# A change to a kernel

A Trainium2 kernel in raw Bass. Each change is traced through the code before it is run; then its result is given, and at the end why.

## The inputs

From the reference program:

~~~python
D_MODEL = 2048
BATCH = 1
SEQ = 256
DEPTH = 1
HEAD_DIM = 128
N_MIX_HEADS = D_MODEL // HEAD_DIM
A_HEADS = N_MIX_HEADS // 4
B_HEADS = (N_MIX_HEADS - A_HEADS) // 2
C_HEADS = N_MIX_HEADS - A_HEADS - B_HEADS
A_DK = HEAD_DIM
A_DV = HEAD_DIM
A_W = A_HEADS * A_DK
B_W = B_HEADS * HEAD_DIM
C_W = C_HEADS * HEAD_DIM
MIX_W = A_W + B_W + C_W
IN_SPLITS = [A_W, A_W, A_W, A_W, B_W, B_W, B_W, B_HEADS, C_W, C_W, C_W]
IN_COLS = sum(IN_SPLITS)
A_CHUNK = 64
B_Q_BLOCK = 128
C_BLOCK = 256
C_TOPK = 3
C_Q_BLOCK = 64
D_FF = 5632
CONV_W = 3
PLE_DIM = 256
EPS = 1e-6
TINY = 1e-30
NEG = -1e30
MIX_WIDTH = D_MODEL
BLOCK = 128
SWA_HEADS = 16
SWA_KV_HEADS = 2
SWA_HEAD_DIM = 64
SWA_GROUP = SWA_HEADS // SWA_KV_HEADS
WINDOW = 128
REL_BUCKETS = 32
REL_MAX_DIST = 128
MLA_HEADS = 8
MLA_Q_RANK = 384
MLA_KV_RANK = 128
MLA_NOPE_DIM = 128
MLA_ROPE_DIM = 64
MLA_V_DIM = 128
MLA_QK_DIM = MLA_NOPE_DIM + MLA_ROPE_DIM
ROPE_THETA = 10000.0
D_FF_2 = 4 * D_MODEL
OFF_SWA_Q = 0
def setup_inputs(seed=0):
    out = dict(first_inputs(seed))
    for name, value in second_inputs(seed + 1).items():
        if name != "x":
            out[name + "_2"] = value
    return out
def setup_inputs(seed=0):
    import zlib
    import numpy as np
    out = dict(_drawn_inputs(seed))
    spreads = {}
    factors = {'attn_norm': 3.946,
     'fox_bf': 4.395,
     'hgrn_onorm': 8.0,
     'fox_qnorm': 8.0,
     'fox_knorm': 8.0,
     'moba_qnorm': 8.0,
     'moba_knorm': 8.0,
     'ffn_norm': 4.233,
     'conv_b': 8.0,
     'ple_norm': 64.0,
     'b_mod_2': 5.096,
     'attn_norm_g_2': 8.0,
     'swa_sinks_2': 200.0,
     'rel_bias_2': 12.301,
     'mla_q_norm_g_2': 31.587,
     'mla_kv_norm_g_2': 38.469,
     'mlp_norm_g_2': 22.836,
     'final_norm_g_2': 21.845}
    for name, (base, spread) in spreads.items():
        noise = np.random.default_rng([zlib.crc32(name.encode()), seed]).standard_normal(out[name].shape)
        drawn = base * np.exp(spread * noise) if base else spread * noise
        out[name] = __import__('jax').numpy.asarray(drawn.astype(out[name].dtype))
    for name, factor in factors.items():
        out[name] = (out[name] * factor).astype(out[name].dtype)
    return out
~~~

## The kernel

This version passes the check below. Parts that the changes do not touch are left out, as marked.

~~~python
from contextlib import ExitStack
import numpy as np
import concourse.bass as bass
from concourse import mybir
F32 = mybir.dt.float32
F32R = mybir.dt.float32r
ACT = mybir.ActivationFunctionType
ALU = mybir.AluOpType
AX = mybir.AxisListType
P = 128
T = 256
DM = 2048
KB = DM // P
EPS = 1e-6
TINY = 1e-30
NEG = -1e30
HD = 128
A_H, B_H, C_H = 4, 6, 6
D_FF = 5632
D_FF2 = 8192
SWA_H, SWA_D, SWA_KV = 16, 64, 2
MLA_H, MLA_N, MLA_R = 8, 128, 64
MLA_QR, MLA_KVR = 384, 128
REL = 32
LVL = [1, 2, 4, 8, 16, 32, 64]
LN_SPLIT = 2.0 ** -40
SLOPES = [float(np.float32(2.0) ** np.float32(-8.0 * (i + 1) / C_H)) for i in range(C_H)]
CH = 8
# ... lines 29 to 31 left out
U_A, U_B, U_C = 16, 19, 18
U_OUT = 8
U_FFN1 = 3 * D_FF // P
U_PLEP, U_PLEG = 2, 16
U_IN2 = 16
U_UQ, U_UKV = 3, 2
U_FFN2 = 2 * D_FF2 // P
UNITS = U_A + U_B + U_C + 2 * U_OUT + U_FFN1 + U_PLEP + U_PLEG + U_IN2 + U_UQ + U_UKV + 2 * U_OUT + U_FFN2
RAW = 4
HS = 4
LOOK = 3
NMOD = 2 * 6 * KB
MOD_SLOTS = 2
COLS = {}
# ... lines 46 to 52 left out
def stages(*names):
    return {n: i + 1 for i, n in enumerate(names)}
class Counts:
    def __init__(self, eng, **start):
        self.eng, self.n, self.i, self.per = eng, dict(start), None, {}
    def val(self, name, value):
        step = self.per.get(name, 0)
        return value + self.i * step if step else value
    def loop(self, times, body, **per):
        before = dict(self.n)
# ... lines 63 to 66 left out
        assert all(up[k] == per.get(k, 0) for k in up), (up, per)
# ... lines 68 to 78 stand in the diff
        base = [16512]
        def at(name, shape, off_kb, dt=F32):
            return nc.alloc_sbuf_tensor_at(name, shape, dt, offset=base[0] + int(off_kb * 1024))
# ... lines 82 to 86 left out
        modraw = at("modraw", [P, MOD_SLOTS, 1024], 64)
        cb = at("cb", [P, 2048], 72)
        tbias = at("tbias", [P, SWA_H, T], 64)
        x = at("x", [P, KB, T], 80)
        xs = at("xs", [P, KB, 2, T], 96, F32R)
# ... lines 92 to 98 stand in the diff
        ones = at("ones", [P, P], 181.5)
# ... lines 100 to 102 left out
        mod = at("mod", [P, 6 * KB], 185.75)
        modt = at("modt", [P, 3 * CH], 186.125)
        modp = at("modp", [P, NMOD], 186.25)
        gmod = at("gmod", [P, 2 * KB], 187)
# ... lines 107 to 111 left out
        sq = at("sq", [P, 2, 4, T], T0)
        rstd = at("rstd", [P, T], T0 + 9)
# ... lines 114 to 120 left out
        kq = at("kq", [P, A_H, T], T0 + 4)
        atd = at("atd", [P, 2, 512], T0 + 8)
        at01 = at("at01", [P, 512], T0 + 12)
        vtok = at("vtok", [P, 2, 512], T0 + 14)
# ... lines 125 to 134 left out
        cossin = at("cossin", [P, 2, T], T0 + 17)
        perm = at("perm", [P, P], T0 + 19)
        rtmp = at("rtmp", [P, 2, T], T0 + 3)
        relb = at("relb", [REL + 1, SWA_H], T0)
        oneh = at("oneh", [REL + 1, 384], T0 + 8.5)
        rrow = at("rrow", [SWA_H, 384], T0 + 10)
# ... lines 141 to 145 left out
        cv = at("cv", [P, 2, T], 166.25)
# ... lines 147 to 153 stand in the diff
        s_modl = [sem(f"mod_loaded{i}") for i in range(MOD_SLOTS)]
        s_modu, s_mod = sem("mod_used"), sem("mod_ready")
# ... lines 156 to 158 left out
        s_crow, s_cw, s_cb = map(sem, ("c_silu_ready", "c_silu_written", "c_spread"))
        s_x = [sem(f"x_loaded{g}") for g in range(4)]
        s_w0, s_const = sem("first_half_loaded"), sem("constants_loaded")
        s_hc, s_scl, s_tap = sem("low_half_copied"), sem("block_scaled"), sem("last_tap_ready")
        s_ones = sem("ones_ready")
# ... lines 164 to 166 left out
        s_ha, s_hv, s_hp = map(sem, ("hgrn_act", "hgrn_dve", "hgrn_pe"))
# ... lines 168 to 174 left out
        s_rl, s_rp, s_rr, s_rw, s_rb = map(sem, (
            "rel_loaded", "rel_rows_psum", "rel_rows_sbuf", "rel_rows_written", "bias_loaded"))
# ... lines 177 to 181 left out
        cols = lambda name: par[:, COLS[name][0]:COLS[name][0] + COLS[name][1]]
        col = lambda name, k=0: par[:, COLS[name][0] + k:COLS[name][0] + k + 1]
# ... lines 184 to 195 left out
        J_FOX, J_MOBA, J_SWA, J_MLA = 0, B_H, B_H + C_H, B_H + C_H + SWA_H
        J_END = J_MLA + MLA_H
        N_ATTN, N_FFN, N_PLE, N_ATTN2, N_MLP2, N_FINAL = range(6)
        XS = {}
# ... lines 200 to 217 left out
        XPAIR = [xs[:, k, :, :] for k in range(KB)]
# ... lines 219 to 221 left out
        SCALED = {"B": U_A, "C": U_A + U_B, "out": U_A + U_B + U_C,
                  "pleg": U_A + U_B + U_C + 2 * (D_FF // P)}
        hpairs = lambda buf, n=CH: [hs[:, buf, j, :, :] for j in range(n)]
        GAIN_XS = {N_ATTN: "attn", N_FFN: "ffn", N_PLE: "ple", N_ATTN2: "attn2", N_MLP2: "mlp2"}
# ... lines 226 to 232 stand in the diff
        IN2_HALVES = 2 * (U_IN2 + U_UQ + U_UKV)
        MLA_J = 5
        SQ_EIGHT, SQ_QUAD, SQ_PLE = 5, 3, 10
        SUM_EIGHT, SUM_QUAD, SUM_PLE = (9, 13), (7,), (14, 22, 30)
# ... lines 237 to 242 stand in the diff
        mla_steps = lambda i: share(MLA_H + JOB_LAG, i, MLA_J, 2 * U_OUT)
        qt = lambda t: slice(t * P, (t + 1) * P)
        into = lambda j, n: strip[:, 2 * B_H - 1 - j:2 * B_H - 1 - j + n]
        spread = lambda j, n: ident[0:n, j:j + 1].to_broadcast([n, P])
        part = lambda t: slice(P * t, P * (2 * t + 1))
# ... lines 248 to 265 left out
        def swa_job(h):
# ... lines 267 to 273 stand in the diff
            r = slice(MLA_R * (h % 2), MLA_R * (h % 2) + MLA_R)
            return dict(scores=lambda t: [(sec[:, QN + h, qt(t)], sec[:, KN + h, 0:keys(t)]),
                                          (sec[r, QR + h // 2, qt(t)], sec[r, KR, 0:keys(t)])],
                        bias=causal, scale=(MLA_N + MLA_R) ** -0.5, slope=None, sink=None,
# ... lines 278 to 310 left out
        def _(pool):
            pool.dma_start(crow[:, :], a["c"]).then_inc(s_c, 16)
            pool.wait_ge(s_raw[1], 16)
            for n in range(MOD_SLOTS):
                pool.dma_start(modraw[:, n, :], a["wmod"][n, :, :]).then_inc(s_modl[n], 16)
            pool.wait_ge(s_crow, 1)
# ... lines 317 to 323 stand in the diff
                                   a["wmod"][bass.ds(i * MOD_SLOTS + (MOD_SLOTS + n), 1), :, :]
                                   .rearrange("a p n -> p a n")).then_inc(s_modl[n], 16)
            pool.wait_ge(s_xs, XS["attn2"] + 16)
# ... lines 327 to 338 stand in the diff
        def _(pe):
            c = Counts(pe, h=0, b=0, hp=0)
            def unit(kind, src, xwait=None, between=None, joined=False):
# ... lines 342 to 371 left out
            def square_sums(n, g):
                pe.wait_ge(s_sqs, 4 * n + g + 1)
                nc.tensor.matmul(PS[4][:, 0:T], ones[:, :], sqs[:, g, :], start=g == 0, stop=g == 3).then_inc(s_ssq, 1)
# ... lines 375 to 402 left out
            def job_step(j0, make, n, j):
# ... lines 404 to 422 left out
                if 0 <= j - 2 < n:
# ... lines 424 to 427 left out
# ... lines 428 to 441 stand in the diff
                        qs = (kq[:, h, qt(t if lv < 128 else 1)] if lv else sec[:, S1 + h, qt(t)])
# ... lines 443 to 452 stand in the diff
                                                    ident[:, :])
# ... lines 454 to 460 stand in the diff
                        nc.tensor.matmul(o[:, q:q + P], vtok[:, 0, hc], atd[:, 0, hc], start=True, stop=True)
# ... lines 462 to 479 stand in the diff
                if 0 <= i - FOX_V < B_H // 2:
                    pe.wait_ge(s_scl, SCALED["C"])
# ... lines 482 to 499 left out
            def eights(name, between, n):
                for u in range(U_OUT):
                    unit("eight", XPAIR[0:8], XS[name] if u == 0 else None, lambda q: between(2 * u + q))
                for u in range(U_OUT):
                    unit("eight", XPAIR[8:16], XS[name] + 8 if u == 0 else None,
                         lambda q: early_sums(n, 2 * u + q, SUM_EIGHT))
            eights("mix", moba, N_FFN)
            def down(buf):
                c.n["hp"] += CH
                pe.wait_ge(s_h, c.val("hp", c.n["hp"]))
                for _ in range(KB // 2):
                    unit("eight", hpairs(buf))
# ... lines 512 to 518 stand in the diff
# ... lines 519 to 597 left out
            ups(XPAIR, name="mlp2")
# ... lines 599 to 609 left out
        def _(act):
# ... lines 611 to 625 left out
            def step(after=None, between=None, first=None, late=None):
                for q in range(2):
                    if first and q == 0:
                        first()
                    rnd(c.n["h"] + LOOK)
                    c.n["h"] += 1
                    if after and q == 0:
                        after()
                    if late and q == 1:
                        late()
                    if between:
                        between(q)
# ... lines 638 to 646 stand in the diff
            low_half_a = lambda: half_copy(tk_a)
# ... lines 648 to 666 left out
            def root(n):
                act.wait_ge(s_ssq, 4 * n + 4)
                nc.scalar.activation(RSTD[n][:, :], PS[4][:, 0:T], ACT.Sqrt, scale=1.0 / DM, bias=col("eps")).then_inc(s_rms, 1)
# ... lines 670 to 730 left out
            def entry(i):
                if i < 2:
                    squares(N_ATTN, 2 + i)
# ... lines 734 to 783 stand in the diff
                    act.wait_ge(s_hv, HV["done"])
                    act.wait_ge(s_scl, SCALED["C"])
# ... lines 786 to 833 left out
# ... lines 834 to 842 stand in the diff
                                     bias=cvp[:, 4 * j + 3:4 * j + 4]).then_inc(s_tap, 1)
            def gelu(j):
                c.n["g"] += 1
                act.wait_ge(s_conv, c.val("g", c.n["g"]))
                nc.scalar.activation(gel[:, j, :], cv[:, j % 2, :], ACT.Gelu_apprx_tanh).then_inc(s_gel, 1)
            def h_hi(buf, j):
                c.n["y"] += 1
# ... lines 850 to 864 stand in the diff
                         late=last if j == n - 1 else None if j else late)
            def hi_p():
                act.wait_ge(s_p, 16)
                for k in range(2):
                    nc.scalar.activation(XP[k][:, 0, :], pin[:, k, :], ACT.Copy).then_inc(s_yh, 1)
# ... lines 870 to 955 left out
            def mla(i):
                if i < MLA_H // 2:
                    v_copy(7, i)
# ... lines 959 to 964 stand in the diff
                    step((lambda: h_hi(buf, j - 1)) if j else first)
# ... lines 966 to 981 left out
        def _(dve):
            c = Counts(dve, h=0, b=0, c=0, m=0, g=0, y=0, l=0, t=0)
            def link(*ins):
                for i in ins:
                    i.then_inc(s_dch, 1)
                c.n["c"] += len(ins)
                dve.wait_ge(s_dch, c.val("c", c.n["c"]))
# ... lines 989 to 993 left out
            def half(before=None, after=None):
                if before:
                    dve.wait_ge(s_used, c.val("h", c.n["h"]))
                    before()
                sub(c.n["h"] + LOOK)
                if after:
                    after()
                c.n["h"] += 1
# ... lines 1002 to 1007 left out
            def take(dst):
                nc.vector.tensor_reduce(dst, bank()[:, :].rearrange("p (a t) -> p t a", a=2), AX.X, ALU.add
# ... lines 1010 to 1016 stand in the diff
                nc.vector.tensor_tensor(dst, tmp, by[:, :], ALU.mult).then_inc(s_scl, 1)
# ... lines 1018 to 1036 left out
            def mods(n, where=None):
                dst = modp if where is None else modt
                for j in range(n):
                    m = c.n["m"]
                    v = 16 * (m // 2 + 1)
                    dve.wait_ge(s_modl[m % 2], v + c.i * (8 * c.per["m"]) if c.per else v)
                    o = m if where is None else where + j
                    nc.vector.tensor_tensor_reduce(out=modraw[:, m % 2, :], in0=modraw[:, m % 2, :],
                                                   in1=cb[:, (m % 2) * 1024:(m % 2 + 1) * 1024],
# ... lines 1046 to 1055 stand in the diff
                def second(i):
                    if into_next and i:
                        lo_x(into_next, [i - 1])
                    early_adds(n, i, SQ_EIGHT + 1, 4)
                    mods(nmod * (i % 2))
                for part in range(2):
                    if part:
                        dve.wait_ge(s_oe, jobs_done)
                    for k in range(8 * part, 8 * part + 8):
                        lo(XS[name], k, mix[:, k, :])
                    for i in range(2 * U_OUT):
                        half((lambda: add_blocks([i - 1], gate)) if i else None,
                             after=lambda: (second(i) if part else between(i)))
                    tail(lambda: add_blocks([KB - 1], gate))
                if into_next:
                    lo_x(into_next, [KB - 1])
                square_adds(n, 3)
# ... lines 1073 to 1130 left out
                            m = nc.vector.scalar_tensor_tensor(prob[:, J % 3, part(t)], s, d["scale"], b, ALU.mult, ALU.add)
                        else:
                            m = nc.vector.scalar_tensor_tensor(prob[:, J % 3, part(t)], b, d["slope"], s, ALU.mult, ALU.add)
# ... lines 1134 to 1140 left out
                        m = nc.vector.tensor_scalar(stat(J, 0), stat(J, 3), d["sink"], -1.0, ALU.max, ALU.mult)
# ... lines 1142 to 1162 left out
            def entry(i):
                if i < 3:
                    square_adds(N_ATTN, i)
                if i == 2:
                    square_adds(N_ATTN, 3)
                if i == 3:
                    dve.wait_ge(s_cact, 1)
# ... lines 1170 to 1187 stand in the diff
                if lv < 64:
# ... lines 1189 to 1191 left out
                nc.vector.tensor_tensor(left(kq[:, :, :], lv), end, left(b, lv), ALU.subtract).then_inc(s_hv, 1)
# ... lines 1193 to 1203 left out
            def right(v, m):
# ... lines 1205 to 1212 stand in the diff
                    link(nc.vector.tensor_tensor(lbs, lbs, lbe, ALU.mult))
                    link(nc.vector.tensor_tensor(lbc, lbs, lbs, ALU.subtract))
# ... lines 1215 to 1253 stand in the diff
                    decays(k)
                if r == 1 and 0 <= k < len(LEVELS):
                    lv = LEVELS[k]
                    dve.wait_ge(s_ha, HA[f"exp{lv}"])
# ... lines 1258 to 1276 stand in the diff
            def fox(i):
                head_norm(0, S0, gsc[:, 0:1], cols("fk"), i)
                if i == FOX_V:
                    nc.vector.tensor_scalar(z, z, cols("bf")[0:B_H, :], None, ALU.add).then_inc(s_fv, 1)
# ... lines 1281 to 1295 left out
            def moba(i):
# ... lines 1297 to 1303 stand in the diff
                    dve.wait_ge(s_conv, c.val("g", c.n["g"] - 1))
                take_scaled(hg[:, q, 2:T + 2], tk, rstd)
            def conv(j):
                q, g = j % 2, c.n["g"]
                w = lambda i: cvp[:, 4 * j + i:4 * j + i + 1]
                dve.wait_ge(s_tap, c.val("g", g + 1))
                link(nc.vector.scalar_tensor_tensor(cv[:, q, :], hg[:, q, 1:T + 1], w(1), cv[:, q, :], ALU.mult, ALU.add))
                nc.vector.scalar_tensor_tensor(cv[:, q, :], hg[:, q, 0:T], w(0), cv[:, q, :], ALU.mult, ALU.add).then_inc(s_conv, 1)
                c.n["g"] += 1
# ... lines 1313 to 1323 left out
            def h_lo(buf, j):
                l = c.n["l"]
                dve.wait_ge(s_hh, c.val("l", l + 1))
# ... lines 1327 to 1329 left out
            def gates(n, first=None, lo_first=None, nmod=0, m0=None, rooted=None):
# ... lines 1331 to 1341 stand in the diff
            def units(n, ev, first=None, lo_first=None, h_lo_of=None, nmod=0, m0=None, last=None):
                for j in range(n):
                    half((lambda: ev(j - 1)) if j else first,
                         after=(lambda: h_lo_of(j - 1)) if j and h_lo_of else (lo_first if j == 0 else None))
# ... lines 1346 to 1396 left out
            def ple_add(j):
# ... lines 1398 to 1406 stand in the diff
                    rms_ready(N_PLE)
# ... lines 1408 to 1415 left out
                half((lambda: (ple_in(0), ple_in(1))) if j == 2 else None, after=lambda: ple_second(j))
# ... lines 1417 to 1432 stand in the diff
                    dve.wait_ge(s_hrms, 4)
                    link(nc.vector.reciprocal(hvr[:, :, :], hvr[:, :, :]))
                if i == LAT + 3:
# ... lines 1436 to 1440 left out
# ... lines 1441 to 1449 stand in the diff
# ... lines 1450 to 1493 left out
def kernel(**inputs):
# ... lines 1495 to 1500 left out
    def tiles(m):
        k, n = m.shape
        return m.reshape(k // P, P, n // P, P).transpose(2, 1, 0, 3)
    w = np.zeros((UNITS, P, 2, 8, P), f32)
    at = [0]
    def put(t, per_half):
        b, _, k, _ = t.shape
        if per_half == 0:
            w[at[0]:at[0] + b] = t.reshape(b, P, 2, 8, P)
            at[0] += b
        else:
            t = t.reshape(b // (2 * per_half), 2, per_half, P, k, P).transpose(0, 3, 1, 2, 4, 5)
            n = t.shape[0]
            w[at[0]:at[0] + n, :, :, 0:per_half * k] = t.reshape(n, P, 2, per_half * k, P)
            at[0] += n
# ... lines 1516 to 1522 stand in the diff
# ... lines 1523 to 1557 left out
    for name, key in (("attn", "attn_norm"), ("ffn", "ffn_norm"), ("ple", "ple_norm"), ("attn2", "attn_norm_g_2"),
                      ("mlp2", "mlp_norm_g_2"), ("final", "final_norm_g_2"), ("fq", "fox_qnorm"), ("fk", "fox_knorm"),
                      ("mq", "moba_qnorm"), ("mk", "moba_knorm"), ("onorm", "hgrn_onorm"), ("lb", "lb_logits"),
                      ("qn", "mla_q_norm_g_2"), ("kvn", "mla_kv_norm_g_2"), ("bmod", "b_mod_2")):
# ... lines 1562 to 1579 left out
    oneh = (np.arange(REL + 1)[:, None] == bucket[None, :]).astype(f32)
    rel = np.concatenate([i["rel_bias_2"], np.full((1, SWA_H), NEG, f32)], axis=0)
    half = MLA_R // 2
# ... lines 1583 to 1585 left out
    cossin = np.stack([np.cos(ang), sign * np.sin(ang)], axis=1).astype(f32)
    swap = np.where(np.arange(P) % MLA_R < half, np.arange(P) + half, np.arange(P) - half)
    perm = (np.arange(P)[:, None] == swap[None, :]).astype(f32)
    arrays = {
        "w": w.reshape(UNITS, P, 2048),
        "wmod": np.ascontiguousarray(i["w_mod_2"][0].T).reshape(6 * KB, P, 2, 1024).transpose(0, 2, 1, 3).reshape(NMOD, P, 1024),
# ... lines 1592 to 1598 stand in the diff
# ... lines 1599 to 1606 left out
~~~

## The check

Each version is built for the chip and then run in the instruction-level simulator with its race detector on. The run must end, and the outputs must be finite and agree with the reference within bounds. A version can fail by a data race, a semaphore race, a deadlock, NaN or inf, wrong values, a read of memory that it has not written, or a refusal by the build. The simulator fills memory that was never written with NaN and refuses most reads of bytes that still belong to an earlier tile.

## Change 1, to the kernel above

~~~diff
--- before.py
+++ after.py
@@ -68,11 +68,19 @@
         self.i, self.per = None, {}
         for k in up:
             self.n[k] = before[k] + times * up[k]
-HA = stages("exp_nf", "lb_exp", "vtok", "ln", "sig_q", "sig_g",
-            *[f"exp{m}" for m in LVL + [128]], "at01", "sq", "rms")
-HV = stages("lb_d", "ln_in", "w_free_q", "w_free_g", "silu_g",
-            *[x for m in LVL + [128] for x in (f"dec{m}", f"kq{m}")], "rstd", "done")
-HP = stages("vT", "lvl0", *[f"lvl{m}" for m in LVL + [128]], "o", "var", "rstd")
+H_EXP, H_REC, H_KEY, H_LNIN, H_LN, H_SCAN, H_SIGQ, H_SILUQ = 10, (12, 14), 16, 18, 19, 20, 22, 24
+H_V, H_LV, H_STEP, H_GATE = 26, 26, 4, 36
+H_END = H_LV + H_STEP * (len(LVL) + 1)
+def timed(*events):
+    return stages(*[n for _, n in sorted(events, key=lambda e: e[0])])
+HA = timed((H_EXP, "exp_nf"), (H_EXP, "lb_exp"), (H_LN, "ln"), (H_SIGQ, "sig_q"), (H_V + 1, "vtok"),
+           *[(H_LV + H_STEP * n + 1, f"exp{m}") for n, m in enumerate(LVL + [128])], (H_GATE, "sig_g"),
+           (H_END, "at01"), (H_END + 1, "sq"), (H_END + 2, "rms"))
+HV = timed((H_EXP, "lb_d"), (H_LNIN, "ln_in"), (H_SCAN, "w_free_q"), (H_SILUQ, "silu_q"),
+           *[(H_LV + H_STEP * n + d, f"{w}{m}") for n, m in enumerate(LVL + [128]) for d, w in ((0, "dec"), (1, "kq"))],
+           (H_GATE + 1, "silu_g"), (H_END + 2, "rstd"), (H_END + 3, "done"))
+HP = timed((H_V, "vT"), *[(H_LV + H_STEP * n, f"lvl{m}") for n, m in enumerate([0] + LVL + [128])],
+           (H_END + 1, "o"), (H_END + 2, "var"), (H_END + 3, "rstd"))
 def build(nc, a):
     ctx = ExitStack()
     with ctx:
@@ -92,7 +100,9 @@
         mix = at("mix", [P, KB, T], 128)
         xc = at("xc", [P, KB // 2, 2, T], 128, F32R)
         rstd_a = at("rstd_a", [P, T], 143)
-        tk_a = at("tk_a", [P, 2, T], 141)
+        tk_a = at("tk_a", [P, 3, T], 140)
+        cum = at("cum", [P, A_H, T], 132)
+        gsig = at("gsig", [P, A_H, T], 128)
         sec = at("sec", [P, 37, T], 144)
         S0, S1 = 0, 19
         ident = at("ident", [P, P], 181)
@@ -147,7 +157,7 @@
         gel = at("gel", [P, CH, T], 168.25)
         cvp = at("cvp", [P, 4 * CH], 176.25)
         PS = [ctx.enter_context(nc.psum_tensor(f"ps{i}", [P, 512], F32)) for i in range(8)]
-        rel_dram = nc.dram_tensor("rel_rows", [SWA_H, P, 384], F32, kind="Internal").ap()
+        rel_dram = nc.dram_tensor("rel_rows", [SWA_H, 384], F32, kind="Internal").ap()
         c_dram = nc.dram_tensor("c_silu", [KB, P], F32, kind="Internal").ap()
         s_raw = [sem(f"raw_loaded{i}") for i in range(RAW)]
         s_round, s_split, s_used, s_evac = map(sem, ("hi_rounded", "lo_ready", "half_used", "block_taken"))
@@ -226,7 +236,6 @@
         MOD_UNIT = 3
         JOB_LAG = 3
         LEVELS = LVL + [128]
-        LV0 = 10
         FOX_V, FOX_J, MOBA_N = 8, 13, 2 * U_C - 8
         MOBA_J = 1
         REL_AT, LAT, SWA_J = 5, 16, 20
@@ -237,6 +246,8 @@
         def share(n, i, first, end):
             i, m = i - first, end - first
             return range(n * i // m, n * (i + 1) // m) if 0 <= i < m else ()
+        IN2_MODS = 21
+        POOL_MODS = (NMOD - IN2_MODS + 1) // 2 * 2
         fox_steps = lambda i: share(B_H + JOB_LAG, i, FOX_J, MOBA_N)
         moba_steps = lambda i: share(C_H + JOB_LAG, i, MOBA_J, 2 * U_OUT)
         swa_steps = lambda i: share(SWA_H + JOB_LAG, i, SWA_J, IN2_HALVES)
@@ -267,7 +278,7 @@
             r = slice(SWA_D * (h % 2), SWA_D * (h % 2) + SWA_D)
             kv = h // (SWA_H // SWA_KV)
             return dict(scores=lambda t: [(sec[r, SWA_Q + h // 2, qt(t)], sec[r, SWA_K + kv, 0:keys(t)])],
-                        bias=tbias[:, h, :], scale=SWA_D ** -0.5, slope=None, sink=col("sink", h),
+                        bias=tbias[:, h, ::-1], scale=SWA_D ** -0.5, slope=None, sink=col("sink", h),
                         v=[vt[:, 0, q * P + kv * SWA_D:q * P + (kv + 1) * SWA_D] for q in range(2)],
                         rows=r, out=mix[r, h // 2, :])
         def mla_job(h):
@@ -317,7 +328,7 @@
             pool.dma_start(c_dram, crow[:, :]).then_inc(s_cw, 16)
             pool.wait_ge(s_cw, 16)
             pool.dma_start(cb[:, :], bass.AP(tensor=c_dram.tensor, offset=0, ap=[[0, P], [1, KB * P]])).then_inc(s_cb, 16)
-            with pool.Fori(0, NMOD // MOD_SLOTS - 1) as i:
+            with pool.Fori(0, POOL_MODS // MOD_SLOTS - 1) as i:
                 for n in range(MOD_SLOTS):
                     pool.wait_ge(s_modu, i * MOD_SLOTS + n + 1)
                     pool.dma_start(modraw[:, n:n + 1, :],
@@ -327,12 +338,16 @@
             pool.wait_ge(s_mod, 1)
             pool.dma_start(relb[:, :], a["rel"]).then_inc(s_rl, 16)
             pool.dma_start(oneh[:, :], a["oneh"]).then_inc(s_rl, 16)
+            for m in range(POOL_MODS, NMOD):
+                pool.wait_ge(s_modu, m - MOD_SLOTS + 1)
+                pool.dma_start(modraw[:, m % MOD_SLOTS, :], a["wmod"][m, :, :]).then_inc(s_modl[m % MOD_SLOTS], 16)
             pool.wait_ge(s_rr, 1)
-            pool.dma_start(rel_dram, rrow[:, :].unsqueeze(1).to_broadcast([SWA_H, P, 384])).then_inc(s_rw, 16)
+            pool.dma_start(rel_dram, rrow[:, :]).then_inc(s_rw, 16)
             pool.wait_ge(s_rw, 16)
-            for h in range(SWA_H):
-                src = bass.AP(tensor=rel_dram.tensor, offset=h * P * 384 + P - 1, ap=[[384 - 1, P], [1, T]])
-                pool.dma_start(tbias[:, h, :], src).then_inc(s_rb, 16)
+            pool.wait_ge(s_modu, NMOD)
+            for g in range(4):
+                src = bass.AP(tensor=rel_dram.tensor, offset=g * 4 * 384, ap=[[1, P], [384, 4], [1, T]])
+                pool.dma_start(tbias[:, 4 * g:4 * g + 4, :], src).then_inc(s_rb, 16)
             pool.dma_start(cossin[:, :, :], a["cossin"]).then_inc(s_cs, 16)
             pool.dma_start(perm[:, :], a["perm"]).then_inc(s_cs, 16)
         @block.tensor
@@ -428,14 +443,8 @@
                     for q in range(3):
                         m = nc.tensor.transpose(PS[6][:, qt(q)], prob[:, J % 3, qt(q)], ident[:, :])
                     m.then_inc(s_tr, 1)
-            for u in range(U_A):
-                unit("full", XPAIR, XS["attn"] if u == 0 else None)
-                if u == 1:
-                    pe.wait_ge(s_ones, 2)
-                    for g in range(4):
-                        square_sums(N_ATTN, g)
             def level(lv):
-                pe.wait_ge(s_hv, HV[f"kq{lv}"] if lv else HV["silu_g"])
+                pe.wait_ge(s_hv, HV[f"kq{lv}"] if lv else HV["silu_q"])
                 for t in range(2 if lv < 128 else 1):
                     for h in range(A_H):
                         ks = (kq if lv else kk)[:, h, qt(t)]
@@ -443,10 +452,10 @@
                         m = nc.tensor.matmul(PS[4 + t][:, h * P:(h + 1) * P], ks, qs, start=True, stop=True)
                 m.then_inc(s_hp, 1)
             def hgrn(i):
-                k, r = divmod(i - LV0, 3)
-                if i == 0:
+                k, r = divmod(i - H_LV, H_STEP)
+                if i == H_V:
                     pe.wait_ge(s_const, 48)
-                    pe.wait_ge(s_scl, SCALED["B"])
+                    pe.wait_ge(s_scl, 3 * A_H)
                     for t in range(2):
                         for h in range(A_H):
                             m = nc.tensor.transpose(PS[6 + t][:, h * P:(h + 1) * P], sec[:, S1 + 8 + h, qt(t)],
@@ -454,7 +463,7 @@
                     m.then_inc(s_hp, 1)
                 if r == 0 and 0 <= k <= len(LEVELS):
                     level(([0] + LEVELS)[k])
-                if i == LV0 + 3 * len(LEVELS) + 1:
+                if i == H_END + 1:
                     pe.wait_ge(s_ha, HA["at01"])
                     for h in range(A_H):
                         o, q, hc = PS[6 + h // 2], (h % 2) * T, slice(h * P, (h + 1) * P)
@@ -462,18 +471,24 @@
                         nc.tensor.matmul(o[:, q + P:q + T], vtok[:, 0, hc], at01[:, hc], start=True, stop=False)
                         m = nc.tensor.matmul(o[:, q + P:q + T], vtok[:, 1, hc], atd[:, 1, hc], start=False, stop=True)
                     m.then_inc(s_hp, 1)
-                if i == LV0 + 3 * len(LEVELS) + 2:
+                if i == H_END + 2:
                     pe.wait_ge(s_ha, HA["sq"])
                     for h in range(A_H):
                         m = nc.tensor.matmul(PS[4][0:A_H, 0:T], into(h, A_H), kq[:, h, :], start=h == 0, stop=h == A_H - 1)
                     m.then_inc(s_hp, 1)
-                if i == LV0 + 3 * len(LEVELS) + 3:
+                if i == H_END + 3:
                     pe.wait_ge(s_hv, HV["rstd"])
                     for h in range(A_H):
                         m = nc.tensor.matmul(PS[4 + h // 2][:, (h % 2) * T:(h % 2 + 1) * T], spread(h, A_H),
                                              kk[0:A_H, 0, :], start=True, stop=True)
                     m.then_inc(s_hp, 1)
-            for u in range(U_B):
+            for u in range(U_A):
+                unit("full", XPAIR, XS["attn"] if u == 0 else None, lambda q: hgrn(2 * u + q))
+                if u in (1, 2):
+                    pe.wait_ge(s_ones, 2)
+                    square_sums(N_ATTN, 2 * u - 2)
+                    square_sums(N_ATTN, 2 * u - 1)
+            for u in range(U_A, U_A + U_B):
                 unit("full", XPAIR, between=lambda q: hgrn(2 * u + q))
             def fox(i):
                 head_norm(0, i)
@@ -512,7 +527,7 @@
             def ups(src, n=CH, name=None, late_sums=None):
                 for j in range(n):
                     unit("full", src, XS[name] if name and j == 0 else None)
-                    if j == 0 and late_sums is not None:
+                    if j == 1 and late_sums is not None:
                         square_sums(late_sums, 2)
                         square_sums(late_sums, 3)
             ups(XFFN, name="ffn", late_sums=N_FFN)
@@ -638,9 +653,10 @@
             def half_copy(tmps):
                 n = c.n["t"]
                 act.wait_ge(s_used, c.val("h", c.n["h"]))
-                if n >= 2:
-                    act.wait_ge(s_scl, c.val("t", n - 1))
-                nc.scalar.activation(tmps[:, n % 2, :], PS[c.n["b"] % 4][:, T:2 * T], ACT.Copy).then_inc(s_hc, 1)
+                slots = tmps.shape[1]
+                if n >= slots:
+                    act.wait_ge(s_scl, c.val("t", n - slots + 1))
+                nc.scalar.activation(tmps[:, n % slots, :], PS[c.n["b"] % 4][:, T:2 * T], ACT.Copy).then_inc(s_hc, 1)
                 c.n["t"] += 1
                 c.n["b"] += 1
             low_half = lambda: half_copy(tk)
@@ -734,50 +750,52 @@
                 if i == 2:
                     act.wait_ge(s_c, 16)
                     nc.scalar.activation(cexp[:, :], crow[:, :], ACT.Exp, scale=-1.0).then_inc(s_cact, 1)
-                if i == 4:
+                if i == 6:
                     root(N_ATTN)
-            for u in range(U_A):
-                step(between=lambda q: entry(2 * u + q), first=low_half_a if u else None)
             q4, f4, g4 = (sec[:, S1 + o:S1 + o + 4, :] for o in (0, 4, 12))
             def hgrn(i):
-                k, r = divmod(i - LV0, 3)
-                if i == 0:
-                    act.wait_ge(s_scl, SCALED["B"])
+                k, r = divmod(i - H_LV, H_STEP)
+                if i == H_EXP:
+                    act.wait_ge(s_scl, A_H)
                     nc.scalar.activation(kq[:, :, :], f4, ACT.Exp, scale=-1.0).then_inc(s_ha, 1)
                     act.wait_ge(s_hv, HV["lb_d"])
                     nc.scalar.activation(small[:, 20:24], small[:, 16:20], ACT.Exp).then_inc(s_ha, 1)
-                if i == 2:
+                if i == H_LN:
+                    act.wait_ge(s_hv, HV["ln_in"])
+                    nc.scalar.activation(f4, f4, ACT.Ln)
+                    nc.scalar.activation(kq[:, :, :], kq[:, :, :], ACT.Ln, scale=1.0 / LN_SPLIT).then_inc(s_ha, 1)
+                if i == H_SIGQ:
+                    act.wait_ge(s_hv, HV["w_free_q"])
+                    act.wait_ge(s_scl, 2 * A_H)
+                    nc.scalar.activation(kq[:, :, :], q4, ACT.Sigmoid).then_inc(s_ha, 1)
+                if i == H_V + 1:
+                    act.wait_ge(s_cw, 16)
                     act.wait_ge(s_hp, HP["vT"])
                     for t in range(2):
                         m = nc.scalar.activation(vtok[:, t, :], PS[6 + t][:, :], ACT.Copy)
                     m.then_inc(s_ha, 1)
-                if i == 5:
-                    act.wait_ge(s_hv, HV["ln_in"])
-                    nc.scalar.activation(f4, f4, ACT.Ln)
-                    nc.scalar.activation(kq[:, :, :], kq[:, :, :], ACT.Ln, scale=1.0 / LN_SPLIT).then_inc(s_ha, 1)
-                if i == 7:
-                    act.wait_ge(s_hv, HV["w_free_q"])
-                    nc.scalar.activation(kq[:, :, :], q4, ACT.Sigmoid).then_inc(s_ha, 1)
-                if i == 9:
-                    act.wait_ge(s_hv, HV["w_free_g"])
-                    nc.scalar.activation(kq[:, :, :], g4, ACT.Sigmoid).then_inc(s_ha, 1)
+                if i == H_GATE:
+                    act.wait_ge(s_scl, U_A)
+                    nc.scalar.activation(gsig[:, :, :], g4, ACT.Sigmoid).then_inc(s_ha, 1)
                 if r == 1 and 0 <= k < len(LEVELS):
                     act.wait_ge(s_hv, HV[f"dec{LEVELS[k]}"])
                     nc.scalar.activation(kq[:, :, :], kq[:, :, :], ACT.Exp).then_inc(s_ha, 1)
-                if i == LV0 + 3 * len(LEVELS):
+                if i == H_END:
                     act.wait_ge(s_hp, HP["lvl128"])
                     nc.scalar.activation(at01[:, :], PS[4][:, :], ACT.Copy).then_inc(s_ha, 1)
-                if i == LV0 + 3 * len(LEVELS) + 1:
+                if i == H_END + 1:
                     act.wait_ge(s_hp, HP["o"])
                     for g in range(2):
                         m = nc.scalar.activation(kq[:, 2 * g:2 * g + 2, :].rearrange("p a t -> p (a t)"),
                                                  PS[6 + g][:, :], ACT.Square)
                     m.then_inc(s_ha, 1)
-                if i == LV0 + 3 * len(LEVELS) + 2:
+                if i == H_END + 2:
                     act.wait_ge(s_hp, HP["var"])
                     nc.scalar.activation(kk[0:A_H, 0, :], PS[4][0:A_H, 0:T], ACT.Sqrt, scale=1.0 / HD,
                                          bias=col("eps")[0:A_H, :]).then_inc(s_ha, 1)
-            for u in range(U_B):
+            for u in range(U_A):
+                step(between=lambda q: (entry(2 * u + q), hgrn(2 * u + q)), first=low_half_a if u else None)
+            for u in range(U_A, U_A + U_B):
                 step(between=lambda q: hgrn(2 * u + q), first=low_half_a)
             def fox(i):
                 if i == 0:
@@ -834,9 +852,9 @@
             eights("out", J_MOBA, J_SWA, moba, N_FFN, "ffn")
             act.dma_start(pin[:, :, :], a["p"]).then_inc(s_p, 16)
             c.n["b"] = FIRST["ffn1"][1]
-            def tap(j):
-                g = c.n["g"]
-                act.wait_ge(s_scl, c.val("t", c.n["t"]))
+            def tap(j, back=1, ahead=0):
+                g = c.n["g"] + ahead
+                act.wait_ge(s_scl, c.val("t", c.n["t"] - back + 1))
                 if g >= 2:
                     act.wait_ge(s_gel, c.val("g", g - 1))
                 nc.scalar.activation(cv[:, j % 2, :], hg[:, j % 2, 2:T + 2], ACT.Identity, scale=cvp[:, 4 * j + 2:4 * j + 3],
@@ -850,15 +868,16 @@
                 act.wait_ge(s_hy, c.val("y", c.n["y"]))
                 nc.scalar.activation(hs[:, buf, j, 0, :], yf[:, (c.n["y"] - 1) % 2, :], ACT.Copy).then_inc(s_hh, 1)
             def gates(n=CH, first=None, after=None, rooted=None):
-                def rooted_tap():
-                    root(rooted)
-                    tap(0)
                 for j in range(n):
                     if j == 0:
                         step(first=first, after=after)
+                    elif rooted is not None and j == 1:
+                        step(first=low_half)
+                    elif rooted is not None and j == 2:
+                        step(first=low_half, after=lambda: (root(rooted), tap(0, 2, 0)),
+                             late=lambda: (tap(1, 1, 1), gelu(0), gelu(1)))
                     else:
-                        step(first=low_half, after=rooted_tap if j == 1 and rooted is not None else (lambda: tap(j - 1)),
-                             late=lambda: gelu(j - 1))
+                        step(first=low_half, after=lambda: tap(j - 1), late=lambda: gelu(j - 1))
             def ups(buf, n=CH, after=None, late=None, last=None):
                 for j in range(n):
                     step(first=low_half if j or after else None, after=(lambda: h_hi(buf, j - 1)) if j else after,
@@ -959,6 +978,7 @@
                 for j in mla_steps(i):
                     job_step(J_MLA, mla_job, MLA_H, j)
             eights("out2", J_MLA, J_END, mla, N_MLP2)
+            act.wait_ge(s_mod, 2)
             norm(N_MLP2, mod[:, 3 * KB:4 * KB])
             def ups2(buf, first=None):
                 for j in range(CH):
@@ -1010,7 +1030,7 @@
                                         ).then_inc(s_evac, 1)
             def take_scaled(dst, tmps, by):
                 n = c.n["t"]
-                tmp = tmps[:, n % 2, :]
+                tmp = tmps[:, n % tmps.shape[1], :]
                 dve.wait_ge(s_hc, c.val("t", n + 1))
                 nc.vector.tensor_tensor(tmp, bank()[:, 0:T], tmp, ALU.add).then_inc(s_evac, 1)
                 dve.wait_ge(s_evac, c.val("b", c.n["b"]))
@@ -1046,10 +1066,10 @@
                                                    scale=1.0, scalar=0.0, op0=ALU.mult, op1=ALU.add,
                                                    accum_out=dst[:, o:o + 1]).then_inc(s_modu, 1)
                     c.n["m"] += 1
-            def fulls(n, ev, nmod=lambda j: 0, between=lambda i: None, late=False):
+            def fulls(n, ev, nmod=lambda j: 0, between=lambda i: None, late=0):
                 for j in range(n):
-                    half((lambda: ev(j - 1)) if j > (2 if late else 0) else None, after=lambda: between(2 * j))
-                    half((lambda: (ev(0), ev(1))) if late and j == 2 else None,
+                    half((lambda: ev(j - 1)) if j > late else None, after=lambda: between(2 * j))
+                    half((lambda: [ev(k) for k in range(late)]) if late and j == late else None,
                          after=lambda: (between(2 * j + 1), mods(nmod(j))))
                 tail(lambda: ev(n - 1))
             def eights(name, jobs_done, between, n, gate=None, nmod=0, into_next=None):
@@ -1170,18 +1190,15 @@
                     link(nc.vector.tensor_scalar(cexp[:, :], cexp[:, :], 1.0, None, ALU.add))
                     link(nc.vector.reciprocal(cexp[:, :], cexp[:, :]))
                     nc.vector.tensor_tensor(crow[:, :], crow[:, :], cexp[:, :], ALU.mult).then_inc(s_crow, 1)
-                if i == 4:
+                if i == 6:
                     rms_ready(N_ATTN)
-                if i == 2 * MOD_UNIT:
-                    dve.wait_ge(s_cb, 16)
             keep = lambda base: lambda j: take_scaled(sec[:, base + j, :], tk_a, rstd_a)
-            fulls(U_A, keep(S1), lambda j: 2 - j % 2 if j >= MOD_UNIT else 0, entry, late=True)
-            dve.wait_ge(s_const, 48)
+            A_DST = [4, 5, 6, 7, 0, 1, 2, 3, *range(8, 16)]
             q4, f4, i4, g4 = (sec[:, S1 + o:S1 + o + 4, :] for o in (0, 4, 8, 12))
             lbd, lbe, lbs, lbc, oml = (small[:, o:o + 4] for o in (16, 20, 24, 28, 32))
             def decays(k):
                 lv, prev = LEVELS[k], ([0] + LEVELS)[k]
-                b = i4 if lv == 128 else f4
+                b = cum if lv == 128 else f4
                 n = A_H * T // (2 * lv)
                 end = left(b, lv)[:, :, lv - 1:lv].to_broadcast([P, n, lv])
                 dve.wait_ge(s_hp, HP[f"lvl{prev}"])
@@ -1205,8 +1222,8 @@
                 return v.rearrange("p h (n a m) -> p (h n) a m", a=2, m=m)[:, :, 1, :]
             mixf = mix[:, 0:4, :].rearrange("p h t -> p (h t)")
             def hgrn(i):
-                k, r = divmod(i - LV0, 3)
-                if i == 0:
+                k, r = divmod(i - H_LV, H_STEP)
+                if i == H_EXP:
                     nc.vector.tensor_tensor(lbd, cols("lb"), cols("lb"), ALU.subtract).then_inc(s_hv, 1)
                     dve.wait_ge(s_ha, HA["lb_exp"])
                     link(nc.vector.reciprocal(lbs, lbe))
@@ -1215,39 +1232,37 @@
                     link(nc.vector.tensor_scalar(oml, lbc, -1.0, 1.0, ALU.mult, ALU.add))
                     link(nc.vector.tensor_scalar(kk[:, :, :], kq[:, :, :], 1.0 / TINY, None, ALU.min))
                     link(nc.vector.tensor_scalar(kq[:, :, :], kk[:, :, :], 1.0, None, ALU.add))
-                if i in (1, 2):
-                    half = kq[:, 2 * i - 2:2 * i, :]
-                    link(nc.vector.reciprocal(half, half))
-                if i == 3:
+                if i in H_REC:
+                    n = 2 * H_REC.index(i)
+                    link(nc.vector.reciprocal(kq[:, n:n + 2, :], kq[:, n:n + 2, :]))
+                if i == H_KEY:
                     link(*[nc.vector.scalar_tensor_tensor(kk[:, h, :], kk[:, h, :], oml[:, h:h + 1], kq[:, h, :],
                                                           ALU.mult, ALU.mult) for h in range(A_H)])
                     link(*[nc.vector.tensor_scalar(kq[:, h, :], kq[:, h, :], oml[:, h:h + 1], lbc[:, h:h + 1],
                                                    ALU.mult, ALU.add) for h in range(A_H)])
-                if i == 4:
+                if i == H_LNIN:
                     nc.vector.tensor_scalar(f4, kq[:, :, :], LN_SPLIT, None, ALU.max)
                     nc.vector.tensor_scalar(kq[:, :, :], kq[:, :, :], TINY, LN_SPLIT, ALU.max, ALU.min).then_inc(s_hv, 1)
-                if i == 6:
+                if i == H_SCAN:
                     dve.wait_ge(s_ha, HA["ln"])
                     nc.vector.tensor_tensor(f4, f4, kq[:, :, :], ALU.add).then_inc(s_hv, 1)
                     dve.wait_ge(s_hv, HV["w_free_q"])
-                    dve.wait_ge(s_hp, HP["vT"])
                     for h in range(A_H):
                         for t in range(2):
-                            m = nc.vector.tensor_tensor_scan(i4[:, h, qt(t)], ones[:, :], f4[:, h, qt(t)], 0.0,
+                            m = nc.vector.tensor_tensor_scan(cum[:, h, qt(t)], ones[:, :], f4[:, h, qt(t)], 0.0,
                                                              ALU.mult, ALU.add)
                     link(m)
-                if i == 7:
+                if i == H_SCAN + 1:
                     for h in range(A_H):
                         for t in range(4):
                             s = slice(64 * t, 64 * t + 64)
                             m = nc.vector.tensor_tensor_scan(f4[:, h, s], ones[:, 0:64], f4[:, h, s], 0.0,
                                                              ALU.mult, ALU.add)
                     link(m)
-                if i in (8, 9):
-                    name, v = ("q", q4) if i == 8 else ("g", g4)
-                    dve.wait_ge(s_ha, HA["sig_" + name])
-                    nc.vector.tensor_tensor(v, v, kq[:, :, :], ALU.mult).then_inc(s_hv, 1)
-                    dve.wait_ge(s_hv, HV["w_free_g" if i == 8 else "silu_g"])
+                if i == H_SILUQ:
+                    dve.wait_ge(s_ha, HA["sig_q"])
+                    nc.vector.tensor_tensor(q4, q4, kq[:, :, :], ALU.mult).then_inc(s_hv, 1)
+                    dve.wait_ge(s_hv, HV["silu_q"])
                 if r == 0 and 0 <= k < len(LEVELS):
                     if k == 0:
                         dve.wait_ge(s_hm, 16)
@@ -1258,19 +1273,26 @@
                     nc.vector.tensor_tensor(left(kq[:, :, :], lv), left(kq[:, :, :], lv), left(kk[:, :, :], lv), ALU.mult)
                     nc.vector.tensor_tensor(right(kq[:, :, :], lv), right(kq[:, :, :], lv), right(q4, lv),
                                             ALU.mult).then_inc(s_hv, 1)
-                if i == LV0 + 3 * len(LEVELS) + 2:
+                if i == H_GATE + 1:
+                    dve.wait_ge(s_ha, HA["sig_g"])
+                    nc.vector.tensor_tensor(g4, g4, gsig[:, :, :], ALU.mult).then_inc(s_hv, 1)
+                if i == H_END + 2:
+                    dve.wait_ge(s_hv, HV["silu_g"])
                     dve.wait_ge(s_ha, HA["rms"])
                     nc.vector.reciprocal(kk[0:A_H, 0, :], kk[0:A_H, 0, :]).then_inc(s_hv, 1)
                     link(*[nc.vector.scalar_tensor_tensor(mixf[:, 512 * g:512 * (g + 1)], PS[6 + g][:, :], cols("onorm"),
                                                           g4[:, 2 * g:2 * g + 2, :].rearrange("p h t -> p (h t)"),
                                                           ALU.mult, ALU.mult) for g in range(2)])
-                if i == LV0 + 3 * len(LEVELS) + 3:
+                if i == H_END + 3:
                     dve.wait_ge(s_hp, HP["rstd"])
                     for g in range(2):
                         m = nc.vector.tensor_tensor(mixf[:, 512 * g:512 * (g + 1)], mixf[:, 512 * g:512 * (g + 1)],
                                                     PS[4 + g][:, :], ALU.mult)
                     m.then_inc(s_hv, 1)
-            fulls(U_B, keep(S0), between=hgrn)
+            fulls(U_A, lambda j: keep(S1)(A_DST[j]), between=lambda i: (entry(i), hgrn(i)), late=3)
+            fulls(U_B, keep(S0), between=lambda i: hgrn(2 * U_A + i))
+            dve.wait_ge(s_const, 48)
+            dve.wait_ge(s_cb, 16)
             link(nc.vector.tensor_scalar(gsc[:, 0:1], cols("fq"), HD ** -0.5, None, ALU.mult),
                  nc.vector.tensor_scalar(gsc[:, 1:2], cols("mq"), HD ** -0.5, None, ALU.mult))
             z = sec[0:B_H, S0 + 18, :]
@@ -1297,7 +1319,7 @@
                 for j in moba_steps(i):
                     job_step(J_MOBA, moba_job, C_H, j)
             dve.wait_ge(s_oe, J_MOBA)
-            eights("mix", J_SWA, moba, N_FFN, nmod=1, into_next="ffn")
+            eights("mix", J_SWA, moba, N_FFN, into_next="ffn")
             def gate_in(j):
                 q = j % 2
                 if c.n["g"] >= 2:
@@ -1331,11 +1353,12 @@
                 def late():
                     rms_ready(rooted)
                     dve.wait_ge(s_used, c.n["h"])
-                    gate_in(0)
-                    conv(0)
+                    for j in range(2):
+                        gate_in(j)
+                        conv(j)
                 for j in range(n):
-                    if j == 1 and rooted is not None:
-                        half(after=late)
+                    if rooted is not None and j in (1, 2):
+                        half(after=late if j == 2 else None)
                     else:
                         half((lambda: gate_in(j - 1)) if j else first, after=(lambda: conv(j - 1)) if j else lo_first)
                     half(after=lambda: mods(nmod, m0 if m0 is None else m0 + j * nmod))
@@ -1398,9 +1421,10 @@
                 dve.wait_ge(s_ps, j + 1)
                 link(nc.vector.tensor_tensor(up[:, j % 2, :], yf[:, j % 2, :], mix[:, j, :], ALU.mult))
                 nc.vector.tensor_tensor(x[:, j, :], x[:, j, :], up[:, j % 2, :], ALU.add).then_inc(s_pled, 1)
-            rest = NMOD - c.n["m"]
+            rest = NMOD - IN2_MODS - c.n["m"]
+            assert rest >= 0 and NMOD - IN2_MODS >= 4 * KB
             def ple_first(j):
-                mods(rest * (j + 1) // U_PLEG - rest * j // U_PLEG)
+                mods(len(share(rest, j, 3, U_PLEG)))
                 if j == 0:
                     square_adds(N_PLE, 3)
                 if j == 2:
@@ -1417,16 +1441,19 @@
             tail(lambda: ple_in(U_PLEG - 1))
             ple_add(U_PLEG - 1)
             square_adds(N_ATTN2, 3)
-            parts = modp[:, :].rearrange("p (n a) -> p n a", a=2)
-            link(nc.vector.tensor_tensor(mod[:, :], parts[:, :, 0], parts[:, :, 1], ALU.add))
-            link(nc.vector.tensor_tensor(mod[:, :], mod[:, :], cols("bmod"), ALU.add))
+            def mod_parts(n0, n1):
+                part = modp[:, 2 * n0 * KB:2 * n1 * KB].rearrange("p (n a) -> p n a", a=2)
+                m = mod[:, n0 * KB:n1 * KB]
+                link(nc.vector.tensor_tensor(m, part[:, :, 0], part[:, :, 1], ALU.add))
+                link(nc.vector.tensor_tensor(m, m, cols("bmod")[:, n0 * KB:n1 * KB], ALU.add))
             SH1, SC1, G1, SH2, SC2, G2 = (mod[:, KB * i:KB * (i + 1)] for i in range(6))
-            link(nc.vector.tensor_scalar(gmod[:, 0:KB], SC1, 1.0, None, ALU.add),
-                 nc.vector.tensor_scalar(gmod[:, KB:2 * KB], SC2, 1.0, None, ALU.add))
-            link(nc.vector.tensor_tensor(gmod[:, 0:KB], gmod[:, 0:KB], cols("attn2"), ALU.mult))
-            m = nc.vector.tensor_tensor(gmod[:, KB:2 * KB], gmod[:, KB:2 * KB], cols("mlp2"), ALU.mult)
-            m.then_inc(s_mod, 1)
-            dve.wait_ge(s_mod, 1)
+            def gained(n, scale, weight):
+                g = gmod[:, n * KB:(n + 1) * KB]
+                link(nc.vector.tensor_scalar(g, scale, 1.0, None, ALU.add))
+                nc.vector.tensor_tensor(g, g, weight, ALU.mult).then_inc(s_mod, 1)
+                dve.wait_ge(s_mod, n + 1)
+            mod_parts(0, 2)
+            gained(0, SC1, cols("attn2"))
             norm(N_ATTN2, gmod[:, 0:KB], SH1)
             def swa(i):
                 if i == LAT + 2:
@@ -1441,9 +1468,11 @@
                     dve.wait_ge(s_qk, 2)
                 for j in swa_steps(i):
                     if j == 0:
-                        dve.wait_ge(s_rb, 16 * SWA_H)
+                        dve.wait_ge(s_rb, 64)
                     job_step(J_SWA, swa_job, SWA_H, j)
-            fulls(U_IN2, lambda j: take(sec[:, j, :]), between=swa)
+            fulls(U_IN2, lambda j: take(sec[:, j, :]), lambda j: len(share(IN2_MODS, j, 0, 7)), swa)
+            mod_parts(2, 6)
+            gained(1, SC2, cols("mlp2"))
             for k in range(4):
                 lo(XS["cq"], k, sec[:, CQ + k, :])
             for n in range(len(LATENT_DST)):
@@ -1516,7 +1545,9 @@
     w_in = i["w_in"][0]
     a_w, b_w, c_w = A_H * HD, B_H * HD, C_H * HD
     o = 4 * a_w + 3 * b_w
-    put(tiles(w_in[:, 0:o]), 0)
+    put(tiles(w_in[:, a_w:2 * a_w]), 0)
+    put(tiles(w_in[:, 0:a_w]), 0)
+    put(tiles(w_in[:, 2 * a_w:o]), 0)
     put(tiles(w_in[:, o:o + P]), 0)
     put(tiles(w_in[:, o + B_H:o + B_H + 3 * c_w]), 0)
     for k in (0, KB // 2):
@@ -1592,7 +1623,7 @@
         "x": feature_major(i["x"][0]), "p": feature_major(i["p"][0, 0]),
         "c": i["c_2"].reshape(KB, P),
         "par": par, "ident": np.eye(P, dtype=f32), "dist": dist, "causal": causal, "hmask": hmask,
-        "rel": rel, "oneh": oneh, "cossin": cossin, "perm": perm,
+        "rel": rel, "oneh": np.concatenate([oneh[:, 382::-1], oneh[:, 383:]], axis=1), "cossin": cossin, "perm": perm,
     }
     nc = bacc.Bacc("TRN2", target_bir_lowering=False, num_devices=1)
     aps = {}
~~~

### Trace

1. The diff in order.
- Stage tables HA, HV and HP are rebuilt from times.
- tk_a grows to 3 slots at 140; cum (132) and gsig (128) are new.
- rel_dram loses its P copies.
- IN2_MODS=21 and POOL_MODS are new. The swa bias is read reversed.
- Pool gets a shorter Fori, late mod loads and four tbias DMAs.
- PE, ACT and DVE run hgrn from unit A on. square_sums move to u=1,2.
- half_copy and take_scaled use tmps.shape[1].
- fulls takes a numeric late.
- The FFN gates take the first two blocks at j=2.
- mod is finished in two parts, with s_mod reaching 2.
- Weights are put f, q, then the rest. oneh is reversed.

2. Stage numbers. H_LV=26, H_STEP=4, 8 levels, so H_END=58. ACT by time: exp_nf and lb_exp at 10, ln 19, sig_q 22, vtok 27, exp1 27, exp2 31, exp4 35, sig_g 36, exp8 39, ..., exp128 55, at01 58, sq 59, rms 60. At i=27 the vtok branch stands before the exp branch, and the sort is stable with vtok listed first. DVE: lb_d 10, ln_in 18, w_free_q 20, silu_q 24, dec/kq from 26/27, silu_g 37 between kq4 (35) and dec8 (38), rstd 60, done 61: 23 names, 23 increments. PE: vT then lvl0 at 26, lvl1 30, ..., lvl128 58, o 59, var 60, rstd 61. The halves run to 69, so every stage is issued. The numbering agrees.

3. Does late=3 starve the four banks? Units 0 to 3 take banks 0 to 3. At j=3, first half (h=6), DVE does sub(9), then entry(6) waits for the root. ACT at u=3 makes copy n=2 (s_used>=6), rounds 9, then root waits s_ssq>=4. PE issues sums 2,3 after unit 2, needing s_sqs 4, which entry(2) gives. Then DVE h=7 waits s_used>=7 and runs ev(0..2). Unit 3 sits in free bank 3, so half 6 gets used. ACT copy n=3 at u=4 waits s_scl>=1, met by ev(0). ev(3) comes at j=4. A middle copy, n=10, goes to slot 1 and waits s_scl>=8, meaning n=7 of the same slot is consumed. The cycle does not exist.

4. Is the data there for the moved hgrn? A_DST puts f first, and the put order f, q, i, g matches. ev(3) is at h=8, and ACT's exp at 10 waits s_scl>=4. q is complete at h=16; sig_q waits 8. i is complete at h=24; PE at 26 waits 12. g's last block is in the tail before h=32; sig_g at 36 waits 16. ACT's low copy of block 15 is at step 16's first. All are reached before their waits can block.

5. kq reuse: exp (10), reciprocals 12 and 14 on heads 0:2 and 2:4, key at 16, ln_in 18, Ln 19, add at 20 raising w_free_q, Sigmoid 22 after that wait, product at 24, and dec1 at 26 on the same DVE after waiting for silu_q. The old squares at T0 were consumed before rstd existed, hence before s_scl 4. vtok's ACT write now waits s_cw, protecting bytes shared with crow; crow's offset is left out. kk's offset is left out too.

6. cum and gsig. cum 132-136 is written by the DVE scan at 20 (link) and first read at level 128. i4 is no longer overwritten, so dropping the vT wait is sound. gsig 128-132 is written at 36 and read at 37; mixf overwrites it at 60, after silu_g. tk_a 140-143 ends at rstd_a. Block 12 of mix belongs to a moba output, and those jobs run in the mix eights, after the scaled takes. xc shares the range; its uses are left out.

7. Removed waits on DVE: s_const 48 stood ahead of cols("lb"). Is par loaded at i=10? Its load and semaphore are left out. The passing root already reads col("eps") at i=4 with no s_const wait printed, which suggests another wait but does not prove it. s_hm and PE's s_const are now needed at half 26 rather than 42 and 32; the issuing lines are left out, so this remains the open risk. s_cb is waited before any mods, since the A and mix mods are gone.

8. PSUM: level 0 writes PS[4] after silu_q, which follows the root's read. PS[6], PS[7] get vT, are read by ACT before at01, and o waits at01. var writes PS[4] after sq, past the at01 copy. No bank is touched by two engines at once.

9. Mods. NMOD=192, POOL_MODS=172. The Fori has 85 trips, loading 2..171 after the first two. Last waits: 169 and 170. m=172 then waits s_modu>=171, meaning mod 170 freed slot 0; m=191 waits 190. DVE does 0..170 before IN2 (rest plus share over 13 units, summing exactly), then 171..191 in units 0..6, three each. Pool reaches 172 after s_mod 1, raised before IN2. m=171 waits 16*86, and slot 1 has had 86 loads. The copy of modt into modp is left out.

10. tbias covers 64-80, over modraw and cb. Pool waits s_modu>=NMOD=192 before the first DMA, so neither is in use. DVE's s_rb wait is at half 21, mods end at half 13, and the rel work starts at 5: no cycle. Total 4*16=64 matches.

11. Values of the bias. Old: tbias[p,c]=rrow[127-p+c]. New bytes: r'[p+c'], with c'=255-c through ::-1, and r'[k]=rrow[382-k], giving rrow[127-p+c]. The largest offset is 15*384+382=6142 of 6144. The negative step is a free-dimension step; the Trainium skill lists step -1 as an accepted VectorE pattern. Equal.

12. mod in parts: mod_parts(0,2) reads modp 0:64, filled since 171>=64. SH1, SC1 suffice for attn2. mod_parts(2,6) follows the mods and linked swa work on the DVE queue. G1 and SH2 are used later; ACT waits s_mod 2 before reading 3KB:4KB, and the second gained raises it.

13. FFN gates. ACT copies low halves at j=1 and j=2 (t0, t0+1), then root, then tap(0,2,0), which waits s_scl>=t0+1; tap(1,1,1) waits t0+2. PE sums 2,3 come after unit 1, before root. DVE late at local h=4 waits s_used for 4 halves, gate_in(0), conv(0) (tap 1), gate_in(1), conv(1) (tap 2). ACT reaches tap(1) after rounding local half 8, needing half 4 used; sub had already reached 7, so PE can use it. The gelus then wait conv 1 and 2. Both q slots are distinct, and g<2 needs no free wait. No deadlock.

14. Weighing: no printed line yields a fault. The riskiest new access is the tbias DMA over live modraw and cb, closed by `pool.wait_ge(s_modu, NMOD)`. What remains is the unseen loading of par, ident and hmask against earlier use. The forecast is a pass.

Verdict before the run: it passes the check (chance of passing: 79 in 100).

### Result

The version passed the check.

## Why change 1 passed

A near version deadlocked:

~~~text
DeadlockException: Deadlock detected!
simulate(): machine quiescent with 17 timeline(s) still parked — deadlock:
  Core 0: DVE waits for PL, PL waits for DVE.
  The program has branches, so an instruction said to be still to come may never run.
  Core 0: DVE is stuck at I-16221 (CustomDveAnt, kernel.py:1064): mod_loaded0 (Sem108) is 1360 and must be >= 1376. PL I-
~~~

From that version to this one:

~~~diff
--- before.py
+++ after.py
@@ -248,5 +248,5 @@
             return range(n * i // m, n * (i + 1) // m) if 0 <= i < m else ()
         IN2_MODS = 21
-        POOL_MODS = (NMOD - IN2_MODS) // 2 * 2
+        POOL_MODS = (NMOD - IN2_MODS + 1) // 2 * 2
         fox_steps = lambda i: share(B_H + JOB_LAG, i, FOX_J, MOBA_N)
         moba_steps = lambda i: share(C_H + JOB_LAG, i, MOBA_J, 2 * U_OUT)
~~~

The tightest place is the split of the modulation loads around `s_mod`. NMOD is 192 and IN2_MODS is 21. Before the IN2 units, DVE consumes NMOD - IN2_MODS = 171 loads, numbers 0 to 170, and only then does `gained(0, SC1, cols("attn2"))` raise `s_mod` to 1. Pool runs its Fori, waits `pool.wait_ge(s_xs, XS["attn2"] + 16)` and then `pool.wait_ge(s_mod, 1)`, and only then issues the loads from POOL_MODS on. Load 170 must therefore come from the Fori.

`POOL_MODS = (NMOD - IN2_MODS + 1) // 2 * 2` gives 172. The 85 trips load 2 to 171, and the first two loads precede them.

In the near version the expression rounds 171 down to 170. With 84 trips the last load is 169, and slot 0 has had 85 loads, 85 * 16 = 1360. DVE's wait for number 170 is 16 * (170 // 2 + 1) = 1376. The message prints exactly this: mod_loaded0 is 1360 and must be >= 1376, with DVE waiting for PL and PL for DVE. The message is cut before PL's wait. In the code the first wait after the Fori is the one on `s_xs`, so PL is likely parked there, ahead of the wait on `s_mod`; the late loads stand behind both.

The rule comes from the code: every load consumed before a signal must be issued before the producer waits for that signal. The message confirms it.

On a chip. No chip run of this version is shown, and a pass in the simulator leaves that open.

The trace in hindsight. The forecast was right. Step 9 decided it: POOL_MODS 172, 85 trips, loads 2 to 171, DVE taking 0 to 170 before IN2. These recount correctly, as do the 23 DVE stages, the largest offset 6142 and the slot 1 total of 86 loads. Step 9 did not say that the odd 171 makes the rounding direction decisive, and step 14 ranked the tbias DMA above it. Steps 5, 6, 7 and 9 left doubts on unseen lines (`crow` and `kk` offsets, uses of `xc`, the loading of par, ident and hmask, the copy of `modt`); the pass settles them for the simulator only.

To carry over. When a loader's stream is split in pairs around a semaphore wait, compare the last index loaded before the wait with the last index the consumer needs before it raises that semaphore, and check the rounding when the count is odd.
